# A change to a kernel

A Trainium2 kernel in raw Bass. Each change is traced through the code before it is run; then its result is given, and at the end why.

## The inputs

From the reference program:

~~~python
D_MODEL = 1024
BATCH = 1
SEQ = 2048
DEPTH = 1
MIX_WIDTH = D_MODEL
CONV_WIDTH = MIX_WIDTH // 2
CONV_GROUPS = 8
CONV_K = 3
GMLP_WIDTH = MIX_WIDTH - CONV_WIDTH
GMLP_HEADS = 8
GMLP_HEAD_DIM = GMLP_WIDTH // GMLP_HEADS
CHUNK = 128
IN_COLS = 3 * CONV_WIDTH + 2 * GMLP_WIDTH
MEM_LEN = 256
XA_HEADS = 4
XA_HEAD_DIM = D_MODEL // XA_HEADS
N_GROUPS = 4
EXPERTS_PER_GROUP = 8
N_EXPERTS = N_GROUPS * EXPERTS_PER_GROUP
TOP_K = 2
D_EXPERT = D_MODEL // 2
MOE_BLOCK = 128
EPS = 1e-6
kernel_name = "hymba_conv_gmlp_hmoe_layer"
_drawn_inputs = setup_inputs
def setup_inputs(seed: int = 0) -> dict:
    key = jax.random.key(seed)
    ks = jax.random.split(key, 32)
    f32 = jnp.float32
    def nrm(k, shape, fan_in):
        return jax.random.normal(k, shape, f32) * (fan_in ** -0.5)
    def gain(k, shape):
        return 1.0 + 0.01 * jax.random.normal(k, shape, f32)
    L = DEPTH
    return {
        "x": jax.random.normal(ks[0], (BATCH, SEQ, D_MODEL), f32),
        "mem": jax.random.normal(ks[1], (BATCH, MEM_LEN, D_MODEL), f32),
        "g_mix": gain(ks[2], (L, D_MODEL)),
        "w_in": nrm(ks[3], (L, D_MODEL, IN_COLS), D_MODEL),
        "conv_w": nrm(ks[4], (L, CONV_K, CONV_WIDTH), CONV_K),
        "g_v": gain(ks[5], (L, GMLP_WIDTH)),
        "w_s": nrm(ks[6], (L, GMLP_HEADS, CHUNK, CHUNK), CHUNK),
        "b_s": gain(ks[7], (L, GMLP_HEADS, CHUNK)),
        "g_out_conv": gain(ks[8], (L, CONV_WIDTH)),
        "g_out_gmlp": gain(ks[9], (L, GMLP_WIDTH)),
        "w_out": nrm(ks[10], (L, MIX_WIDTH, D_MODEL), MIX_WIDTH),
        "g_xattn": gain(ks[11], (L, D_MODEL)),
        "g_mem": gain(ks[12], (L, D_MODEL)),
        "w_q": nrm(ks[13], (L, D_MODEL, D_MODEL), D_MODEL),
        "w_k": nrm(ks[14], (L, D_MODEL, D_MODEL), D_MODEL),
        "w_v": nrm(ks[15], (L, D_MODEL, D_MODEL), D_MODEL),
        "w_o": nrm(ks[16], (L, D_MODEL, D_MODEL), D_MODEL),
        "g_ffn": gain(ks[17], (L, D_MODEL)),
        "w_grp": nrm(ks[18], (L, D_MODEL, N_GROUPS), D_MODEL),
        "b_grp": 0.01 * jax.random.normal(ks[19], (L, N_GROUPS), f32),
        "w_rt": nrm(ks[20], (L, D_MODEL, N_EXPERTS), D_MODEL),
        "b_rt": 0.01 * jax.random.normal(ks[21], (L, N_EXPERTS), f32),
        "w_gate": nrm(ks[22], (L, N_EXPERTS, D_MODEL, D_EXPERT), D_MODEL),
        "w_up": nrm(ks[23], (L, N_EXPERTS, D_MODEL, D_EXPERT), D_MODEL),
        "w_down": nrm(ks[24], (L, N_EXPERTS, D_EXPERT, D_MODEL), D_EXPERT),
        "g_final": gain(ks[25], (D_MODEL,)),
    }
def setup_inputs(seed=0):
    import zlib
    import numpy as np
    out = dict(_drawn_inputs(seed))
    spreads = {}
    factors = {'g_mix': 3.029,
     'g_v': 8.0,
     'b_s': 5.682,
     'g_out_conv': 5.056,
     'g_out_gmlp': 4.956,
     'g_xattn': 8.0,
     'g_mem': 8.0,
     'g_ffn': 3.985,
     'b_grp': 5.406,
     'b_rt': 7.5,
     'g_final': 5.612}
    for name, (base, spread) in spreads.items():
        noise = np.random.default_rng([zlib.crc32(name.encode()), seed]).standard_normal(out[name].shape)
        drawn = base * np.exp(spread * noise) if base else spread * noise
        out[name] = __import__('jax').numpy.asarray(drawn.astype(out[name].dtype))
    for name, factor in factors.items():
        out[name] = (out[name] * factor).astype(out[name].dtype)
    return out
~~~

## The kernel

This version passes the check below. Parts that the changes do not touch are left out, as marked.

~~~python
from contextlib import ExitStack
import concourse.bass as bass
import concourse.mybir as mybir
import numpy as np
F32 = mybir.dt.float32
F32R = mybir.dt.float32r
BF16 = mybir.dt.bfloat16
I32 = mybir.dt.int32
U32 = mybir.dt.uint32
ALU = mybir.AluOpType
ACT = mybir.ActivationFunctionType
AX = mybir.AxisListType
P = 128
D = 1024
KD = D // P
SEQ = 2048
# ... lines 17 to 19 left out
HEADS = 8
# ... lines 21 to 23 left out
MEM = 256
XHEADS = 4
XDIM = D // XHEADS
GROUPS = 4
PER_GROUP = 8
EXPERTS = GROUPS * PER_GROUP
DE = 512
# ... lines 31 to 35 left out
SLOTS = SEQ * 2 // SLOT + EXPERTS - 1
# ... lines 37 to 43 left out
GAIN_ROWS = at
# ... lines 45 to 57 left out
    waits = [(semaphore, snap(engine, value)) for semaphore, value in waits]
    for semaphore, value in waits:
# ... lines 60 to 65 left out
class Kept:
    def __init__(self, nc, ctx):
# ... lines 68 to 70 left out
        self.cols = sb("gain_cols", [P, GAIN_ROWS])
        self.logits = sb("logits", [P, TILES, GROUPS + EXPERTS])
        self.bias = sb("router_bias", [P, GROUPS + EXPERTS])
# ... lines 74 to 82 left out
def setup(nc, keep, ins):
    with ExitStack() as ctx:
        rows = ctx.enter_context(nc.sbuf_tensor("gain_rows", [GAIN_ROWS, P], F32))
# ... lines 86 to 94 left out
        def _(sp):
            for name in COLS:
# ... lines 97 to 99 left out
                sp.dma_start(rows[COLS[name]:COLS[name] + n, :], src).then_inc(loaded, 16)
            sp.dma_start(keep.bias[:, 0:GROUPS], ins["b_grp"].broadcast_to((P, GROUPS))).then_inc(bias_in, 16)
            sp.dma_start(keep.bias[:, GROUPS:], ins["b_rt"].broadcast_to((P, EXPERTS))).then_inc(bias_in, 16)
# ... lines 103 to 111 left out
        def _(pe):
            pe.wait_ge(loaded, 16 * len(COLS))
            pe.wait_ge(ident_ready, 1)
            pe.transpose(ps[:, 0:GAIN_ROWS], rows[:], keep.ident[0:GAIN_ROWS, 0:GAIN_ROWS]).then_inc(turned, 1)
        @block.vector
        def _(dve):
            dve.wait_ge(turned, 1)
            dve.tensor_copy(keep.cols[:], ps[:, 0:GAIN_ROWS]).then_inc(kept, 1)
def mixer(nc, keep, ins, x1):
    UNITS = 4 + 4 * 4
# ... lines 122 to 124 left out
    col = lambda name, k: keep.cols[:, COLS[name] + k:COLS[name] + k + 1]
    with ExitStack() as ctx:
# ... lines 127 to 160 left out
        half = sb("neg_half", [P, HEADS])
        wo_in, wo_hi_done, wo_lo_done = sem("wo_in"), sem("wo_hi_done"), sem("wo_lo_done")
        raw_in = [sem(f"w_raw_in{b}") for b in range(2)]
# ... lines 164 to 196 left out
        def _(sp):
            def load_x(tiles, t):
                row = snap(sp, (tiles + t) * P)
                sp.wait_ge(xT_ps, tiles + t + 1)
                sp.dma_start(xin[:, t % 2], x[0, bass.ds(row, P), :]).then_inc(x_in[t % 2], 16)
            def load_unit(units, u):
                sp.wait_ge(hi_done, units + (u + 1))
                sp.wait_ge(lo_done, units + (u + 1))
                sp.dma_start(as_unit(w_raw, u), unit_source(u)).then_inc(raw_in[u % 2], 16)
            def step(i, last):
                units = snap(sp, i * UNITS)
                units_next = snap(sp, i * UNITS + UNITS)
                tiles = snap(sp, i * ST)
                tiles_next = snap(sp, i * ST + ST)
                for u in range(2, UNITS):
# ... lines 212 to 222 left out
                for t in range(ST):
                    row = snap(sp, (tiles + t) * P)
                    sp.dma_start(xres[:], x[0, bass.ds(row, P), :]).then_inc(res_in, 16)
# ... lines 226 to 233 left out
                    sp.dma_start(x1[bass.ds(row, P), :], xres[:]).then_inc(x1_out, 16)
# ... lines 235 to 249 left out
        def _(pool):
            def inverse_root(ss, out, n, ready, ms, done, k, ahead=0):
# ... lines 252 to 254 left out
                pool.tensor_tensor(out, out, half[:, 0:out.shape[-1]], ALU.pow).then_inc(done, 1)
# ... lines 256 to 286 left out
            pool.memset(half[:], -0.5).then_inc(pool_const, 1)
# ... lines 288 to 298 left out
        def _(act):
            def split_raw(out, uses16, u, k):
                act.wait_ge(raw_in[u % 2], uses16)
# ... lines 302 to 320 left out
            def step(i, last):
                units = snap(act, i * UNITS)
                units_next = snap(act, i * UNITS + UNITS)
                uses = snap(act, i * (UNITS * 8))
                uses_next = snap(act, i * (UNITS * 8) + UNITS * 8)
# ... lines 326 to 330 left out
                used = snap(act, i * UNITS + 2)
                for u in range(UNITS):
                    g, which = divmod(u - 4, 4)
                    if u + 2 < UNITS:
# ... lines 335 to 385 left out
        def _(dve):
# ... lines 387 to 396 left out
            def turn_x(tiles, t):
                dve.wait_ge(hT_hi_done, tiles + (t + 2))
                cols = slice(t * P, (t + 1) * P)
                dve.tensor_tensor(hT_lo[:, :, cols], bank[:, 2:4, :].rearrange("p b (k n) -> p (b k) n", n=P),
                                  f32(hT_hi[:, :, cols]), ALU.subtract).then_inc(hT_lo_done, 1)
# ... lines 402 to 404 left out
            def step(i, last):
                units = snap(dve, i * UNITS)
                units_next = snap(dve, i * UNITS + UNITS)
                used = snap(dve, i * UNITS + 2)
# ... lines 409 to 412 left out
                for u in range(UNITS):
                    g, which = divmod(u - 4, 4)
                    if u + 2 < UNITS:
# ... lines 416 to 521 left out
        def _(pe):
# ... lines 523 to 530 left out
            def step(i, last):
                units = snap(pe, i * UNITS)
# ... lines 533 to 539 left out
                for u in range(UNITS):
# ... lines 541 to 544 left out
                    if u < 4:
                        for kk in range(2):
                            for t in range(ST):
                                k, cols = 2 * u + kk, slice(t * P, (t + 1) * P)
                                mm = product(pe, bank[:, t], hT_hi[:, k, cols], hT_lo[:, k, cols],
# ... lines 550 to 570 left out
                def out_part(t, part):
                    cols = slice(t * P, (t + 1) * P)
# ... lines 573 to 575 left out
                    for c in range(4 * part, 4 * part + 4):
                        for n_half in range(2):
                            w = slice(n_half * 512, (n_half + 1) * 512)
                            mm = product(pe, bank[:, pair + n_half], yT_hi[:, c, cols], yT_lo[:, c, cols],
# ... lines 580 to 618 left out
def folding(nc, keep, ins, fold):
    MT = MEM // P
    DC = XDIM // P
    with ExitStack() as ctx:
# ... lines 623 to 625 left out
        raw = sb("fold_raw", [P, 2, 2048])
# ... lines 627 to 633 left out
        ssm, rm, half = sb("ssm", [P, MT]), sb("rm", [P, MT]), sb("fold_half", [P, MT])
# ... lines 635 to 643 left out
        col = lambda i: keep.cols[:, COLS["g_xattn"] + i:COLS["g_xattn"] + i + 1]
        mem_raw = raw[:, 1].rearrange("p (t n) -> p t n", t=MT)
# ... lines 646 to 651 left out
        def _(sp):
            sp.dma_start(mem_raw, ins["mem"][0].rearrange("(t p) n -> p t n", p=P)).then_inc(mem_in, 16)
            sp.dma_start(gain[:], ins["g_mem"].broadcast_to((P, D))).then_inc(mem_in, 16)
            by_k = lambda w, h: ins[w][0, :, bass.ds(h * XDIM, XDIM)].rearrange("(k p) n -> p k n", p=P)
            def load_k(h):
                sp.dma_start(raw[:, 0].rearrange("p (k n) -> p k n", k=KD), by_k("w_k", h)).then_inc(k_in, 16)
            def load_v(h):
                sp.dma_start(raw[:, 1].rearrange("p (k n) -> p k n", k=KD), by_k("w_v", h)).then_inc(v_in, 16)
# ... lines 660 to 662 left out
            def step(h, last):
                n = snap(sp, h + 1)
                sp.wait_ge(k_lo, n)
                sp.dma_start(raw[:, 0].rearrange("p (k n) -> p k n", k=KD), by_k("w_q", h)).then_inc(q_in, 16)
                sp.wait_ge(v_lo, n)
                sp.dma_start(raw[:, 1].rearrange("p (c n) -> p c n", c=DC),
                             ins["w_o"][0, bass.ds(h * XDIM, XDIM), :].rearrange("(c p) n -> p c n", p=P)).then_inc(o_in, 16)
# ... lines 670 to 676 left out
        def _(pool):
            pool.memset(half[:], -0.5).then_inc(half_set, 1)
# ... lines 679 to 682 left out
            pool.tensor_tensor(rm[:], rm[:], half[:], ALU.pow).then_inc(mem_r, 1)
        @block.scalar
        def _(act):
# ... lines 686 to 690 left out
            act.activation(w_hi[:, 0], raw[:, 0], ACT.Copy).then_inc(k_hi, 1)
            act.wait_ge(mem_ps, 1)
            act.activation(memT_hi[:], bank[:, 0:4].rearrange("p b (k n) -> p (b k) n", n=MEM), ACT.Copy).then_inc(mem_hi, 1)
            def split_k(h):
                act.wait_ge(k_in, snap(act, h * 16 + 16))
                act.wait_ge(a_ps, snap(act, h + 1))
                act.activation(w_hi[:, 0], raw[:, 0], ACT.Copy).then_inc(k_hi, 1)
            def split_v(h):
                act.wait_ge(v_in, snap(act, h * 16 + 16))
                act.wait_ge(b_ps, snap(act, h + 1))
                act.activation(w_hi[:, 1], raw[:, 1], ACT.Copy).then_inc(v_hi, 1)
            def step(h, last):
# ... lines 703 to 712 left out
                act.activation(w_hi[:, 1], raw[:, 1], ACT.Copy).then_inc(o_hi, 1)
# ... lines 714 to 716 left out
                for i in CHUNKS:
                    mm = act.activation(fold.a_hi[:, i, bass.ds(h * MEM, MEM)], bank[:, 4 + i // 2, (i % 2) * MEM:(i % 2 + 1) * MEM],
# ... lines 719 to 722 left out
                act.activation(fold.b_hi[:, bass.ds(h * MT, MT), :].rearrange("p m n -> p (m n)"),
# ... lines 724 to 729 left out
        def _(dve):
# ... lines 731 to 738 left out
            dve.tensor_tensor(w_lo[:, 0], raw[:, 0], f32(w_hi[:, 0]), ALU.subtract).then_inc(k_lo, 1)
# ... lines 740 to 745 left out
            def step(h, last):
# ... lines 747 to 750 left out
                low(w_lo[:, 1], raw[:, 1], w_hi[:, 1], o_hi, n, o_lo)
                if not last:
                    low(w_lo[:, 0], raw[:, 0], w_hi[:, 0], k_hi, snap(dve, h + 2), k_lo)
                for at, i in enumerate(CHUNKS):
                    here = bass.ds(h * MEM, MEM)
# ... lines 756 to 761 left out
                here = bass.ds(h * MT, MT)
                low(fold.b_lo[:, here, :].rearrange("p m n -> p (m n)"), bank[:, 0:4].rearrange("p b n -> p (b n)"),
                    fold.b_hi[:, here, :].rearrange("p m n -> p (m n)"), b_hi, n, b_lo)
                if not last:
                    low(w_lo[:, 1], raw[:, 1], w_hi[:, 1], v_hi, snap(dve, h + 2), v_lo)
            low(w_lo[:, 1], raw[:, 1], w_hi[:, 1], v_hi, 1, v_lo)
            heads(dve, step)
        @block.tensor
        def _(pe):
# ... lines 771 to 780 left out
            def step(h, last):
                n = snap(pe, h + 1)
                n16 = snap(pe, h * 16 + 16)
                def project(b, out, ready, done):
                    pe.wait_ge(ready, n)
                    for c in range(DC):
                        for k in range(KD):
                            cols = slice(c * P, (c + 1) * P)
                            mm = product(pe, bank[:, out, c * MEM:(c + 1) * MEM], wide(w_hi, b)[:, k, cols],
                                         wide(w_lo, b)[:, k, cols], memT_hi[:, k], memT_lo[:, k], k == 0, k == KD - 1)
# ... lines 791 to 795 left out
                for c in range(DC):
                    for k in range(KD):
                        mm = pe.transpose(bank[:, 2 * c + k // 4, (k % 4) * P:(k % 4 + 1) * P],
                                          wide(raw, 0)[:, k, c * P:(c + 1) * P], keep.ident[:])
# ... lines 800 to 804 left out
                for k in CHUNKS:
                    if k == 2:
                        pe.wait_ge(vT_l, n)
                    for c in range(DC):
                        cols = slice(c * D + k * P, c * D + (k + 1) * P)
                        mm = product(pe, bank[:, 4 + k // 2, (k % 2) * MEM:(k % 2 + 1) * MEM], w_hi[:, 0, cols], w_lo[:, 0, cols],
# ... lines 811 to 813 left out
                for t in range(MT):
                    for nh in range(2):
                        for c in range(DC):
                            cols = slice(c * D + nh * 512, c * D + (nh + 1) * 512)
                            mm = product(pe, bank[:, 2 * t + nh], vT_hi[:, c, t * P:(t + 1) * P], vT_lo[:, c, t * P:(t + 1) * P],
                                         w_hi[:, 1, cols], w_lo[:, 1, cols], c == 0, c == DC - 1)
                mm.then_inc(b_ps, 1)
            heads(pe, step)
def xattn(nc, keep, ins, fold, x1, x2, h3):
    with ExitStack() as ctx:
# ... lines 824 to 835 left out
        wr = sb("w_router", [P, KD, GROUPS + EXPERTS])
        ss1, rs1, ss3, r3, half = [sb(n, [P, 1]) for n in ("ss1", "rs1", "ss3", "r3", "att_half")]
# ... lines 838 to 848 left out
        W = GROUPS + EXPERTS
# ... lines 850 to 859 left out
        def _(sp):
# ... lines 861 to 863 left out
            def step(i):
                if has(i, 1):
                    row, n1, n2 = snap(sp, (i + 1) * P), snap(sp, i + 1), snap(sp, i + 2)
                    wait_apart(sp, sp_passed, (t1_ps, n1))
                    wait_apart(sp, sp_passed, (sq1, n2))
                    sp.dma_start(xa[:], x1[bass.ds(row, P), :]).then_inc(xa_in, 16)
                if has(i, -1):
                    row = snap(sp, (i - 1) * P)
                    stored = snap(sp, i * 16)
                    sp.dma_start(xb[:], x1[bass.ds(row, P), :]).then_inc(xb_in, 16)
                    sp.wait_ge(x2_done, snap(sp, i * 1))
                    sp.dma_start(x2[bass.ds(row, P), :], xb[:]).then_inc(x2_out, 16)
                    sp.wait_ge(h3_done, snap(sp, i + 1))
                    sp.dma_start(h3[bass.ds(row, P), :], h3_sb[:]).then_inc(h3_out, 16)
# ... lines 878 to 881 left out
        def _(pool):
            pool.memset(half[:], -0.5).then_inc(half_set, 1)
            pool.wait_ge(half_set, 1)
            def root1(j):
# ... lines 886 to 889 left out
                pool.tensor_tensor(rs1[:], rs1[:], half[:], ALU.pow).then_inc(ms1b, 1)
                wait_apart(pool, passed, (ms1b, n1))
                pool.tensor_scalar(rs1[:], rs1[:], float(XDIM) ** -0.5, None, ALU.mult).then_inc(r1_done, 1)
            def root3(j):
# ... lines 894 to 897 left out
                pool.tensor_tensor(r3[:], r3[:], half[:], ALU.pow).then_inc(r3_done, 1)
# ... lines 899 to 908 left out
        def _(act):
# ... lines 910 to 914 left out
            def exps(j):
# ... lines 916 to 919 left out
                for h in range(XHEADS):
                    cols = slice(h * MEM, (h + 1) * MEM)
                    e = act.activation(prob[:, cols], scored[:, cols], ACT.Exp, bias=shift[:, h:h + 1], scale=rs1[:],
# ... lines 923 to 955 left out
        def _(dve):
# ... lines 957 to 959 left out
            def keep_logits(j):
                dve.wait_ge(l_ps, snap(dve, j + 1))
                dve.tensor_copy(keep.logits[:, bass.ds(j, 1), :], scored[:, 0:W].unsqueeze(1)).then_inc(logit_done, 1)
# ... lines 963 to 1001 left out
            gain = keep.cols[:, COLS["g_ffn"]:COLS["g_ffn"] + KD]
# ... lines 1003 to 1007 left out
        def _(pe):
# ... lines 1009 to 1016 left out
            def times(out, a_hi, a_lo, b_hi, b_lo, done):
                for k in range(KD):
                    for nh in range(2):
                        cols = slice(nh * 512, (nh + 1) * 512)
                        mm = product(pe, out[:, cols], a_hi[:, k], a_lo[:, k], b_hi[:, k, cols], b_lo[:, k, cols],
                                     k == 0, k == KD - 1)
                mm.then_inc(done, 1)
            def turn3(j):
                pe.wait_ge(h3_done, snap(pe, j + 2))
                pe.wait_ge(pT_l, snap(pe, j + 3) if has(j, 1) else TILES + 1)
                turn(prob_ps, h3_sb, t3_ps)
            def route(j):
                pe.wait_ge(h3T_done, snap(pe, j + 3))
                pe.wait_ge(exp_done, snap(pe, j + 4) if has(j, 2) else TILES + 1)
                for k in range(KD):
                    mm = pe.matmul(scored[:, 0:W], h3T[:, k], wr[:, k], start=(k == 0), stop=(k == KD - 1))
                mm.then_inc(l_ps, 1)
            def step(i):
                if has(i, 0):
                    pe.wait_ge(xT_l, snap(pe, i + 2))
                    pe.wait_ge(exp_done, snap(pe, i + 1))
                    pe.wait_ge(logit_done, snap(pe, i + 1))
                    times(scored, xT_hi, xT_lo, fold.a_hi, fold.a_lo, s_ps)
                if has(i, 1):
                    turn1(i + 1)
                if has(i, -2):
                    turn3(i - 2)
                if has(i, -1):
                    pe.wait_ge(pT_l, snap(pe, i + 1))
                    if has(i, -2):
                        pe.wait_ge(x2_done, snap(pe, i - 1))
                    times(mixed, pT_hi, pT_lo, fold.b_hi, fold.b_lo, o_ps)
                if has(i, -2):
                    route(i - 2)
                if has(i, 0):
                    pe.wait_ge(prob_done, snap(pe, i + 1))
                    pe.wait_ge(pT_l, snap(pe, i + 1))
                    pe.wait_ge(h3T_done, snap(pe, i + 1))
                    turn(prob_ps, prob, p_ps)
            pe.sem_inc(p_ps, 1)
            pe.wait_ge(wr_ready, 1)
            turn1(0)
            steps(pe, step)
            pe.wait_ge(logit_done, TILES + 2)
            turn3(TILES - 1)
# ... lines 1062 to 1068 stand in the diff
        self.rows = sb("token_rows", [P, 2, TILES], U32)
        self.gates = sb("gates", [P, 2, TILES])
        self.plan = sb("plan", [1, 2, SLOTS + 1], I32)
        self.slots = sb("active_slots", [1, 1], I32)
GU, DN = KD, DE // P
UNITS = GU + DN
class Staged:
    def __init__(self, nc, ctx):
        sb = lambda n, d=F32: ctx.enter_context(nc.sbuf_tensor(n, [P, UNITS, 1024], d))
        self.raw, self.hi, self.lo = sb("moe_raw"), sb("moe_w_hi", F32R), sb("moe_w_lo", F32R)
def gate_up_source(ins, expert, k):
    return [ins[w][0, bass.ds(expert, 1), k * P:(k + 1) * P, :].rearrange("e p n -> (e p) n") for w in ("w_gate", "w_up")]
def routing(nc, keep, ins, routed, staged):
    W = GROUPS + EXPERTS
    S1 = SLOTS + 1
    PAIRS = 2 * TILES
    FAR = 3.0e38
    with ExitStack() as ctx:
        sb = lambda n, s, d=F32: ctx.enter_context(nc.sbuf_tensor(n, s, d))
        sem = semaphores(nc, ctx)
        bank = ctx.enter_context(nc.psum_tensor("route_ps", [P, 8, 512], F32))
        bias = keep.bias
        logits = keep.logits
        grp = sb("grp", [P, TILES, 8])
        grp_top, grp_at = sb("grp_top", [P, TILES, 8]), sb("grp_at", [P, TILES, 8], U32)
        grp_exp, grp_sum = sb("grp_exp", [P, TILES, GROUPS]), sb("grp_sum", [P, TILES])
        grp_id = sb("grp_id", [P, TILES])
        mask, far = sb("mask", [P, TILES, GROUPS]), sb("far", [P, TILES, GROUPS])
        inside = sb("inside", [P, TILES, EXPERTS])
        exp_top, exp_at = sb("exp_top", [P, TILES, 8]), sb("exp_at", [P, TILES, 8], U32)
        ids = sb("ids", [P, 2, TILES])
        gap, ratio, den = sb("gap", [P, TILES]), sb("ratio", [P, TILES]), sb("den", [P, TILES])
        chosen = sb("chosen", [P, 2, TILES, EXPERTS])
        both = sb("both", [P, TILES, EXPERTS], BF16)
        PAD_T = TILES // 2
        so_far = sb("so_far", [P, 2, PAD_T + TILES + 1, EXPERTS], BF16)
        last = (TILES - 1).bit_length() % 2
        picked = sb("picked", [P, 2, TILES, EXPERTS])
        before = sb("before", [P, TILES, EXPERTS])
        count_i, slots_i = sb("count_i", [P, EXPERTS], I32), sb("slots_i", [P, EXPERTS], I32)
        PAD_E = EXPERTS // 2
        held = sb("held", [P, 2, EXPERTS])
        sums = sb("held_sums", [P, 2, 2, PAD_E + EXPERTS])
        starts = sb("starts", [P, 2, EXPERTS])
# ... lines 1113 to 1117 left out
        iota_e = sb("iota_e", [P, EXPERTS])
# ... lines 1119 to 1122 left out
        slot = sb("slot", [S1, 3])
        ended, expert = sb("ended", [S1, 3, EXPERTS]), sb("slot_expert", [S1, 3])
        spans = sb("spans", [P, 2, EXPERTS])
        at_slot, at_sum = sb("at_slot", [S1, 2, 3, EXPERTS]), sb("at_sum", [S1, 2, 3])
        second, second_b = sb("second", [S1, 3]), sb("second_b", [S1, 3], BF16)
        row, words = sb("row_before", [S1, 1]), sb("words", [S1, 2])
        made, chain = sem("pool_made"), sem("route_chain")
        staged_in = [sem(f"staged_in{k}") for k in range(GU)]
# ... lines 1131 to 1137 left out
        def _(sp):
            for k in range(GU):
                for half, source in enumerate(gate_up_source(ins, 0, k)):
                    sp.dma_start(staged.raw[:, k, half * DE:(half + 1) * DE], source).then_inc(staged_in[k], 16)
        @block.gpsimd
        def _(pool):
            pool.iota(iota_e[:], pattern=[[1, EXPERTS]], base=0, channel_multiplier=0,
# ... lines 1145 to 1151 left out
            pool.iota(slot[:], pattern=[[1, 3]], base=-1, channel_multiplier=1,
# ... lines 1153 to 1157 left out
            pool.affine_select(out=earlier[:], in_=ones_b[:], compare_op=ALU.is_gt, fill=0.0, base=0,
                               pattern=[[1, P]], channel_multiplier=-1).then_inc(made, 1)
            for k in range(GU):
                pool.wait_ge(staged_hi, k + 1)
                pool.tensor_tensor(staged.lo[:, k], staged.raw[:, k], f32(staged.hi[:, k]), ALU.subtract).then_inc(staged_lo, 1)
        @block.scalar
        def _(act):
            for k in range(GU):
                if k == GU // 2:
                    act.wait_ge(grp_ready, 1)
                    act.activation(grp_exp[:], grp_exp[:], ACT.Exp).then_inc(grp_exped, 1)
                gain = keep.cols[:, COLS["g_ffn"] + k:COLS["g_ffn"] + k + 1]
                act.wait_ge(staged_in[k], 32)
                act.activation(staged.raw[:, k], staged.raw[:, k], ACT.Copy, scale=gain).then_inc(scaled, 1)
                act.wait_ge(scaled, k + 1)
                act.activation(staged.hi[:, k], staged.raw[:, k], ACT.Copy).then_inc(staged_hi, 1)
# ... lines 1174 to 1176 left out
        def _(pe):
# ... lines 1178 to 1180 left out
            pe.matmul(bank[:, 1, 0:EXPERTS], ones_b[:], so_far[:, last, PAD_T + TILES], start=True, stop=True)
# ... lines 1182 to 1189 left out
            pe.matmul(bank[0:S1, 3, 0:1], earlier[0:S1, 0:S1], second_b[:, 0:1], start=True, stop=True).then_inc(ordered, 1)
            pe.wait_ge(words_ready, 1)
            for k in range(2):
                mm = pe.transpose(bank[0:1, 4, k * S1:(k + 1) * S1], words[:, k:k + 1], keep.ident[0:S1, 0:S1])
            mm.then_inc(words_turned, 1)
        @block.vector
        def _(dve):
            steps = [0]
            def link(instruction):
                steps[0] += 1
                instruction.then_inc(chain, 1)
                dve.wait_ge(chain, steps[0])
# ... lines 1202 to 1235 left out
            for c in range(2):
                link(dve.tensor_tensor(chosen[:, c], bcast(iota_e[:], 1, (P, TILES, EXPERTS)),
                                       bcast(ids[:, c], 2, (P, TILES, EXPERTS)), ALU.is_equal))
# ... lines 1239 to 1256 left out
            copy(held[:, 1], bank[:, 1, 0:EXPERTS])
# ... lines 1258 to 1262 left out
            while step < EXPERTS:
                link(dve.tensor_tensor(sums[:, 1 - at, :, PAD_E:], sums[:, at, :, PAD_E:],
                                       sums[:, at, :, PAD_E - step:PAD_E + EXPERTS - step], ALU.add))
                at, step = 1 - at, 2 * step
            end = sums[:, at, 0, PAD_E:]
            link(dve.tensor_tensor(starts[:], sums[:, at, :, PAD_E:], held[:], ALU.subtract))
            link(dve.scalar_tensor_tensor(before[:], bcast(starts[:, 0], 1, (P, TILES, EXPERTS)), float(SLOT),
                                          bank[:, 0].rearrange("p (t e) -> p t e", e=EXPERTS), ALU.mult, ALU.add))
            flat2 = lambda tile: tile[:].rearrange("p c t e -> p (c t) e")
            flat_s = lambda tile: tile[:].rearrange("p c t -> p (c t)")
            for c in range(2):
                link(dve.tensor_tensor(picked[:, c], chosen[:, c], before[:], ALU.mult))
            link(dve.tensor_reduce(flat_s(dest), flat2(picked), AX.X, ALU.add))
            copy(dest_i[:], dest[:])
            link(dve.tensor_scalar(part_i[:, 0], dest_i[:], P - 1, None, ALU.bitwise_and))
            link(dve.tensor_scalar(part_i[:, 1], dest_i[:], 7, None, ALU.arith_shift_right))
            copy(part[:], part_i[:])
            col = lambda k: part[:, k].rearrange("p c t -> p (c t)")
            link(dve.tensor_tensor(place[:], bcast(iota_r[:], 1, (P, PAIRS, P)), bcast(col(0), 2, (P, PAIRS, P)), ALU.is_equal))
            link(dve.tensor_tensor(blocks[:, 0], bcast(iota_r[:, 0:LISTED], 1, (P, PAIRS, LISTED)),
                                   bcast(col(1), 2, (P, PAIRS, LISTED)), ALU.is_equal))
            link(dve.tensor_scalar(blocks[:, 1], blocks[:, 0], iota_p[:], None, ALU.mult))
            dve.tensor_tensor(blocks[:, 2], blocks[:, 0], bcast(iota_t[:], 2, (P, PAIRS, LISTED)), ALU.mult).then_inc(blocks_ready, 1)
            three = (S1, 3, EXPERTS)
            link(dve.tensor_tensor(ended[:], bcast(end[0:S1], 1, three), bcast(slot[:], 2, three), ALU.is_le))
            link(dve.tensor_reduce(expert[:], ended[:], AX.X, ALU.add))
            link(dve.tensor_scalar(expert[:], expert[:], float(EXPERTS - 1), None, ALU.min))
            link(dve.tensor_tensor(ended[:], bcast(iota_e[0:S1], 1, three), bcast(expert[:], 2, three), ALU.is_equal))
            link(dve.scalar_tensor_tensor(spans[:, 0], starts[:, 0], float(SLOT), held[:, 1], ALU.mult, ALU.add))
            link(dve.scalar_tensor_tensor(spans[:, 1], starts[:, 0], -float(SLOT), starts[:, 1], ALU.mult, ALU.add))
            for k in range(2):
                link(dve.tensor_tensor(at_slot[:, k], ended[:], bcast(spans[0:S1, k], 1, three), ALU.mult))
            link(dve.tensor_reduce(at_sum[:].rearrange("p k j -> p (k j)"), at_slot[:].rearrange("p k j e -> p (k j) e"), AX.X, ALU.add))
            link(dve.scalar_tensor_tensor(second[:], slot[:], -float(SLOT), at_sum[:, 0], ALU.mult, ALU.add))
            link(dve.tensor_scalar(second[:], second[:], float(P), None, ALU.is_gt))
            link(dve.scalar_tensor_tensor(second[:], slot[:], 0.0, second[:], ALU.is_ge, ALU.mult))
            dve.tensor_copy(second_b[:], second[:]).then_inc(second_ready, 1)
            link(dve.scalar_tensor_tensor(row[:], slot[:, 0:1], float(SLOT), at_sum[:, 1, 0:1], ALU.mult, ALU.add))
            link(dve.tensor_scalar(row[:], row[:], 0.0, float(2 * SEQ), ALU.max, ALU.min))
            link(dve.tensor_tensor(words[:, 0:1], end[0:S1, EXPERTS - 1:EXPERTS], slot[:, 1:2], ALU.is_gt))
            def field(k, bit, of):
                link(dve.scalar_tensor_tensor(words[:, k:k + 1], of, float(1 << bit), words[:, k:k + 1], ALU.mult, ALU.add))
            field(0, Routed.SECOND, second[:, 1:2])
            field(0, Routed.NEXT, second[:, 2:3])
            field(0, Routed.PREVIOUS, second[:, 0:1])
# ... lines 1308 to 1313 stand in the diff
                                     ALU.mult, ALU.add).then_inc(words_ready, 1)
            copy(routed.slots[:], end[0:1, EXPERTS - 1:EXPERTS])
            dve.wait_ge(listed, 1)
            copy(list_f[:], bank[:, 2, LISTED:2 * LISTED])
            link(dve.scalar_tensor_tensor(list_f[:], list_f[:], float(P), bank[:, 2, 0:LISTED], ALU.mult, ALU.add))
            copy(routed.tokens[:], list_f[:])
            link(dve.tensor_tensor(flat2(picked), flat2(chosen), bcast(spans[:, 1], 1, (P, PAIRS, EXPERTS)), ALU.mult))
            link(dve.tensor_reduce(flat_s(part_f), flat2(picked), AX.X, ALU.add))
            link(dve.tensor_tensor(dest[:], dest[:], part_f[:], ALU.add))
            copy(routed.rows[:], dest[:])
            dve.wait_ge(words_turned, 1)
            copy(routed.plan[:], bank[0:1, 4, 0:2 * S1].rearrange("p (k s) -> p k s", k=2))
def moe(nc, keep, ins, routed, staged, h3, y):
    EARLY = GU - 1
    ON_POOL = (GU + 1, GU + 3)
    w_down = ins["w_down"]
    raw, w_hi, w_lo = staged.raw, staged.hi, staged.lo
    with ExitStack() as ctx:
        sb = lambda n, s, d=F32: ctx.enter_context(nc.sbuf_tensor(n, s, d))
        sem = semaphores(nc, ctx)
        bank = ctx.enter_context(nc.psum_tensor("moe_ps", [P, 8, 512], F32))
        pair = lambda b: bank[:, b:b + 2].rearrange("p b n -> p (b n)")
        by_chunk = lambda ap: ap.rearrange("p (k n) -> p k n", n=P)
        index = [sb(f"token_index_{b}", [P, 1], U32) for b in "AB"]
        tokens = [sb(f"moe_x_{b}", [P, D]) for b in "AB"]
        xT_hi = [sb(f"moe_xT_hi_{b}", [P, KD, P], F32R) for b in "AB"]
        xT_lo = [sb(f"moe_xT_lo_{b}", [P, KD, P], F32R) for b in "AB"]
        silu = [sb(f"silu_{b}", [P, DE]) for b in "AB"]
        hid = [sb(f"hidden_{b}", [P, DE]) for b in "AB"]
        hT_hi = [sb(f"hidT_hi_{b}", [P, DN, P], F32R) for b in "AB"]
        hT_lo = [sb(f"hidT_lo_{b}", [P, DN, P], F32R) for b in "AB"]
        y_sb = [sb(f"y_sb_{b}", [P, D]) for b in "AB"]
        raw_in = [sem(f"moe_raw_in{b}") for b in range(UNITS)]
        hi_done, lo_dve, lo_pool = sem("moe_hi_done"), sem("moe_lo_dve"), sem("moe_lo_pool")
        gu_used, down_used = sem("gu_used"), sem("down_used")
        y_set, index_ready, pool_passed = sem("y_set"), [sem(f"index_ready_{b}") for b in "AB"], sem("moe_pool_passed")
        sp_passed = sem("moe_sp_passed")
        gathered = [sem(f"gathered_{b}") for b in "AB"]
        x_ps = [sem(f"x_ps_{b}") for b in "AB"]
        xT_h = [sem(f"moe_xT_h_{b}") for b in "AB"]
        xT_l = [sem(f"moe_xT_l_{b}") for b in "AB"]
        gu_ps, down_ps = sem("gu_ps"), sem("down_ps")
# ... lines 1356 to 1358 left out
        hT_h = [sem(f"hidT_h_{b}") for b in "AB"]
        hT_l = [sem(f"hidT_l_{b}") for b in "AB"]
        y_kept = [sem(f"y_kept_{b}") for b in "AB"]
        y_out = [sem(f"y_out_{b}") for b in "AB"]
        block = ctx.enter_context(nc.Block())
        gain = lambda k: keep.cols[:, COLS["g_ffn"] + k:COLS["g_ffn"] + k + 1]
        halves = lambda ap: ap.rearrange("p (h n) -> p h n", h=2)
        def word(engine, slot, k=0):
            return engine.value_load(routed.plan[0:1, k, bass.ds(slot, 1)], min_val=0, max_val=(1 << 24) - 1)
        def field(engine, of, first, width=1):
            return snap(engine, (of >> first) & ((1 << width) - 1))
        class Blocks:
            def __init__(self, engine, plan):
                self.has_b, self.next_b, self.had_b = (
                    field(engine, plan, f) for f in (Routed.SECOND, Routed.NEXT, Routed.PREVIOUS))
                self.before = field(engine, plan, Routed.ORDER, 6)
                self.here = snap(engine, self.before + self.had_b)
                self.next = snap(engine, self.here + self.has_b)
        def steps(engine, step):
            step(0, word(engine, 0))
            with engine.Fori(1, SLOTS) as i:
                plan = word(engine, i)
                with engine.If(field(engine, plan, Routed.ACTIVE) == 1):
                    step(i, plan)
        def behind(engine):
            slots = engine.value_load(routed.slots[0:1, 0:1], min_val=EXPERTS, max_val=SLOTS)
            return slots, word(engine, slots)
        def staging(u):
            return (GU + u) % UNITS
        def arrived(i, u):
            return i * 32 + 32
        def lows_of_dve(u):
            return sum(1 for v in range(u + 1) if v not in ON_POOL)
        def split(i, u):
            if u in ON_POOL:
                return lo_pool, i * len(ON_POOL) + (ON_POOL.index(u) + 1)
            return lo_dve, i * (UNITS - len(ON_POOL)) + (GU + lows_of_dve(u))
        @block.sync
        def _(sp):
            def load_gu(expert, k, b):
                for half, source in enumerate(gate_up_source(ins, expert, k)):
                    sp.dma_start(raw[:, b, half * DE:(half + 1) * DE], source).then_inc(raw_in[b], 16)
# ... lines 1401 to 1417 stand in the diff
            def gather(slot, b, count):
                pool.tensor_copy(index[b][:], routed.tokens[:, bass.ds(slot * 2 + b, 1)]).then_inc(index_ready[b], 1)
                wait_apart(pool, pool_passed, (index_ready[b], count))
                pool.indirect_dma_start(out=tokens[b][:], out_offset=None, in_=h3[:, :],
                                        in_offset=bass.IndirectOffsetOnAxis(ap=index[b][:, :1], axis=0)).then_inc(gathered[b], 16)
            def step(i, plan):
                blocks = Blocks(pool, plan)
                next_b, b_next = blocks.next_b, blocks.next
                wait_apart(pool, pool_passed, (x_ps[0], i + 1))
                gather(i + 1, 0, i + 2)
                with pool.If(next_b == 1):
                    wait_apart(pool, pool_passed, (x_ps[1], b_next))
                    gather(i + 1, 1, b_next)
                for u in ON_POOL:
                    pool.wait_ge(hi_done, snap(pool, i * UNITS + (GU + u + 1)))
                    pool.tensor_tensor(w_lo[:, u], raw[:, staging(u)], f32(w_hi[:, u]), ALU.subtract).then_inc(lo_pool, 1)
                if not isinstance(i, int):
                    store(i, blocks, plan)
            def store(i, blocks, plan):
                row = field(pool, plan, Routed.ROW, 13).with_bounds(min_val=0, max_val=2 * SEQ)
                wait_apart(pool, pool_passed, (y_out[0], i * 16))
                wait_apart(pool, pool_passed, (y_out[1], blocks.before * 16))
                wait_apart(pool, pool_passed, (y_kept[0], i + 1))
                pool.dma_start(y[bass.ds(row, P), :], y_sb[0][:]).then_inc(y_out[0], 16)
                with pool.If(blocks.had_b == 1):
                    wait_apart(pool, pool_passed, (y_kept[1], blocks.before + 1))
                    pool.dma_start(y[bass.ds(row + P, P), :], y_sb[1][:]).then_inc(y_out[1], 16)
            gather(0, 0, 1)
            with pool.If(field(pool, word(pool, 0), Routed.SECOND) == 1):
                gather(0, 1, 1)
            for b in range(2):
                pool.memset(y_sb[b][:], 0.0).then_inc(y_set, 1)
            pool.wait_ge(y_set, 2)
            for b in range(2):
                pool.dma_start(y[2 * SEQ + b * P:2 * SEQ + (b + 1) * P, :], y_sb[b][:]).then_inc(y_out[b], 16)
            steps(pool, step)
            slots, plan = behind(pool)
            blocks = Blocks(pool, plan)
            store(slots, blocks, plan)
            wait_apart(pool, pool_passed, (y_out[0], slots * 16 + 16))
            wait_apart(pool, pool_passed, (y_out[1], blocks.here * 16))
        @block.tensor
        def _(pe):
# ... lines 1461 to 1464 left out
            def gate_up(i, b, last):
                for k in range(GU):
# ... lines 1467 to 1470 left out
                    for half in range(2):
                        cols = slice(half * DE, (half + 1) * DE)
                        mm = product(pe, bank[:, 2 + 2 * b + half], xT_hi[b][:, k], xT_lo[b][:, k],
                                     w_hi[:, k, cols], w_lo[:, k, cols], k == 0, k == GU - 1)
# ... lines 1475 to 1478 left out
            def down(i, b, last, final):
                for k in range(DN):
                    if b == 0:
                        semaphore, count = split(i - 1, GU + k) if not final else (
                            (lo_dve, i * (UNITS - len(ON_POOL)) + GU) if k % 2 == 0 else (lo_pool, i * len(ON_POOL)))
                        pe.wait_ge(semaphore, snap(pe, count))
                    for half in range(2):
                        cols = slice(half * 512, (half + 1) * 512)
                        mm = product(pe, bank[:, (0, 6)[b] + half], hT_hi[b][:, k], hT_lo[b][:, k],
                                     w_hi[:, GU + k, cols], w_lo[:, GU + k, cols], k == 0, k == DN - 1)
# ... lines 1489 to 1492 left out
            def turn_hidden(i, had_b, b_here):
# ... lines 1494 to 1496 left out
                with pe.If(had_b == 1):
                    turn(hid[1], bank[:, 5], hid_ps[1])
            def turn_tokens(slot, b_before, has_b, b_until):
                pe.wait_ge(gathered[0], snap(pe, slot * 16 + 16))
                pe.wait_ge(y_kept[1], snap(pe, b_before))
                turn(tokens[0], pair(6), x_ps[0])
                with pe.If(has_b == 1):
# ... lines 1504 to 1506 left out
            def finish(i, had_b, b_done, final=False):
# ... lines 1508 to 1510 left out
                with pe.If(had_b == 1):
# ... lines 1512 to 1515 left out
                with pe.Else():
                    down(i, 0, True, final)
            def step(i, plan):
# ... lines 1519 to 1526 left out
                with pe.If(has_b == 1):
# ... lines 1528 to 1532 left out
                with pe.Else():
# ... lines 1534 to 1541 left out
            turn_tokens(0, 1, field(pe, word(pe, 0), Routed.SECOND), 1)
# ... lines 1543 to 1548 left out
        def _(act):
            def high(i, u):
                b = staging(u)
                act.wait_ge(raw_in[b], snap(act, arrived(i, u)))
                if u < GU:
                    act.wait_ge(gu_used, snap(act, i * GU + (u + 1)))
                elif not isinstance(i, int):
                    act.wait_ge(down_used, snap(act, i * DN - (DN - 1 - (u - GU))))
                act.activation(w_hi[:, u], raw[:, b], ACT.Copy, scale=gain(u) if u < GU else 1.0).then_inc(hi_done, 1)
# ... lines 1558 to 1560 left out
            def turned_hidden(i, had_b, b_before):
                act.wait_ge(hid_ps[0], snap(act, i * 1))
                act.activation(hT_hi[0][:], by_chunk(bank[:, 4]), ACT.Copy).then_inc(hT_h[0], 1)
                with act.If(had_b == 1):
                    act.wait_ge(hid_ps[1], snap(act, b_before))
                    act.activation(hT_hi[1][:], by_chunk(bank[:, 5]), ACT.Copy).then_inc(hT_h[1], 1)
            def turned_tokens(slot, b, count):
                act.wait_ge(x_ps[b], snap(act, count))
                act.activation(xT_hi[b][:], by_chunk(pair((6, 4)[b])), ACT.Copy).then_inc(xT_h[b], 1)
            def turn_next(slot, next_b, b_next):
                turned_tokens(slot, 0, slot + 1)
                with act.If(next_b == 1):
                    turned_tokens(slot, 1, b_next + 1)
# ... lines 1574 to 1577 left out
            def results(i, blocks):
                with act.If(blocks.had_b == 1):
                    result(0, down_ps, blocks.before, i * 1)
                    result(1, down_used, i * DN, blocks.before)
                with act.Else():
                    result(0, down_used, i * DN, i * 1)
            def step(i, plan):
# ... lines 1585 to 1589 left out
                with act.If(has_b == 1):
# ... lines 1591 to 1593 left out
                    gate(i, 1, gu_used, i * GU + GU)
                with act.Else():
                    for u in range(EARLY):
                        high(i, u)
                    gate(i, 0, gu_used, i * GU + GU)
                turn_next(i + 1, blocks.next_b, blocks.next)
                for u in range(EARLY, UNITS):
# ... lines 1601 to 1603 left out
            act.sem_inc(hi_done, GU)
            act.sem_inc(y_kept[0], 1)
            act.sem_inc(y_kept[1], 1)
            turn_next(0, field(act, word(act, 0), Routed.SECOND), 1)
# ... lines 1608 to 1613 left out
        def _(dve):
            def low(i, u):
                b = staging(u)
                if u not in ON_POOL:
                    dve.wait_ge(hi_done, snap(dve, i * UNITS + (GU + u + 1)))
                    if u < GU:
                        dve.scalar_tensor_tensor(w_lo[:, u], raw[:, b], gain(u), f32(w_hi[:, u]),
                                                 ALU.mult, ALU.subtract).then_inc(lo_dve, 1)
                    else:
                        dve.tensor_tensor(w_lo[:, u], raw[:, b], f32(w_hi[:, u]), ALU.subtract).then_inc(lo_dve, 1)
# ... lines 1624 to 1629 left out
            def turned_hidden(i, had_b, b_before):
                dve.wait_ge(hT_h[0], snap(dve, i * 1))
                dve.tensor_tensor(hT_lo[0][:], by_chunk(bank[:, 4]), f32(hT_hi[0][:]), ALU.subtract).then_inc(hT_l[0], 1)
                with dve.If(had_b == 1):
                    dve.wait_ge(hT_h[1], snap(dve, b_before))
                    dve.tensor_tensor(hT_lo[1][:], by_chunk(bank[:, 5]), f32(hT_hi[1][:]), ALU.subtract).then_inc(hT_l[1], 1)
            def turned_tokens(slot, b, count):
                dve.wait_ge(xT_h[b], snap(dve, count))
                dve.tensor_tensor(xT_lo[b][:], by_chunk(pair((6, 4)[b])), f32(xT_hi[b][:]), ALU.subtract).then_inc(xT_l[b], 1)
            def turn_next(slot, next_b, b_next):
                turned_tokens(slot, 0, slot + 1)
                with dve.If(next_b == 1):
                    turned_tokens(slot, 1, b_next)
            def step(i, plan):
# ... lines 1644 to 1648 left out
                with dve.If(has_b == 1):
# ... lines 1650 to 1653 left out
                with dve.Else():
# ... lines 1655 to 1658 left out
                for u in range(EARLY, UNITS):
                    low(i, u)
            dve.sem_inc(lo_dve, GU)
# ... lines 1662 to 1664 left out
            turn_next(0, field(dve, word(dve, 0), Routed.SECOND), 1)
# ... lines 1666 to 1669 left out
def combine(nc, keep, ins, routed, x2, y, out):
    BUFS = 4
    STEPS = TILES // BUFS
    with ExitStack() as ctx:
# ... lines 1674 to 1681 left out
        ss, r, half = sb("final_ss", [P, BUFS]), sb("final_r", [P, BUFS]), sb("final_half", [P, 1])
# ... lines 1683 to 1699 left out
        def _(sp):
            def load(j, b):
                row = snap(sp, j * (BUFS * P) + b * P)
                sp.dma_start(xs[b][:], x2[bass.ds(row, P), :]).then_inc(x_in[b], 16)
            def step(j):
                for b in range(BUFS):
                    row = snap(sp, j * (BUFS * P) + b * P)
                    sp.wait_ge(scaled, snap(sp, j * BUFS + (b + 1)))
                    sp.dma_start(out[0, bass.ds(row, P), :], outs[b][:]).then_inc(stored[b], 16)
# ... lines 1709 to 1717 left out
        def _(pool):
            def gather(j, b):
                for c in range(2):
                    pool.tensor_copy(index[b][c][:], routed.rows[:, c, bass.ds(j * BUFS + b, 1)]).then_inc(index_ready, 1)
                wait_apart(pool, passed, (index_ready, j * (2 * BUFS) + (2 * b + 2)))
                for c in range(2):
                    pool.indirect_dma_start(out=ys[b][c][:], out_offset=None, in_=y[:, :],
                                            in_offset=bass.IndirectOffsetOnAxis(ap=index[b][c][:, :1], axis=0)).then_inc(y_in[b], 16)
            def step(j):
                for b in range(BUFS):
# ... lines 1728 to 1736 left out
                    pool.tensor_tensor(r[:, b:b + 1], r[:, b:b + 1], half[:], ALU.pow).then_inc(root_ready, 1)
            pool.memset(half[:], -0.5).then_inc(half_set, 1)
# ... lines 1739 to 1755 left out
        def _(dve):
            def step(j):
                for b in range(BUFS):
                    n = j * BUFS + (b + 1)
                    gate = lambda c: routed.gates[:, c, bass.ds(j * BUFS + b, 1)]
# ... lines 1761 to 1774 left out
def hybrid_layer_kernel(nc, out, **ins):
    dram = lambda name, rows: nc.dram_tensor(name, (rows, D), F32, kind="Internal").ap()
    x1, x2, h3 = dram("x1", SEQ), dram("x2", SEQ), dram("h3", SEQ)
    y = dram("y_rows", 2 * SEQ + SLOT)
    with ExitStack() as ctx:
# ... lines 1780 to 1785 left out
        routed = Routed(nc, ctx)
# ... lines 1787 to 1791 left out
_INS = ["x", "mem", "g_mix", "w_in", "conv_w", "g_v", "w_s", "b_s", "g_out_conv", "g_out_gmlp", "w_out",
        "g_xattn", "g_mem", "w_q", "w_k", "w_v", "w_o", "g_ffn", "w_grp", "b_grp", "w_rt", "b_rt",
        "w_gate", "w_up", "w_down", "g_final"]
# ... lines 1795 to 1809 left out
~~~

## The check

Each version is built for the chip and then run in the instruction-level simulator with its race detector on. The run must end, and the outputs must be finite and agree with the reference within bounds. A version can fail by a data race, a semaphore race, a deadlock, NaN or inf, wrong values, a read of memory that it has not written, or a refusal by the build. The simulator fills memory that was never written with NaN and refuses most reads of bytes that still belong to an earlier tile.

## Change 1, to the kernel above

~~~diff
--- before.py
+++ after.py
@@ -1062,7 +1062,7 @@
             route(TILES - 1)
 class Routed:
     ACTIVE, SECOND, NEXT, PREVIOUS, ORDER, ROW = 0, 1, 2, 3, 4, 10
-    EXPERT, FOLLOWING = 0, 5
+    EXPERT, FOLLOWING, GOES_ON = 0, 5, 10
     def __init__(self, nc, ctx):
         sb = lambda n, s, d=F32: ctx.enter_context(nc.sbuf_tensor(n, s, d))
         self.tokens = sb("block_tokens", [P, LISTED], U32)
@@ -1308,6 +1308,8 @@
             field(0, Routed.ROW, row[:])
             copy(words[:, 1:2], expert[:, 1:2])
             field(1, Routed.FOLLOWING, expert[:, 2:3])
+            link(dve.tensor_tensor(row[:], end[0:S1, EXPERTS - 1:EXPERTS], slot[:, 2:3], ALU.is_gt))
+            field(1, Routed.GOES_ON, row[:])
             link(dve.tensor_scalar(words[:, 0:1], words[:, 0:1], float(1 << Routed.ORDER), None, ALU.add))
             dve.wait_ge(ordered, 1)
             dve.scalar_tensor_tensor(words[:, 0:1], bank[0:S1, 3, 0:1], float(1 << Routed.ORDER), words[:, 0:1],
@@ -1401,17 +1403,25 @@
             def step(i, plan):
                 experts = word(sp, i, 1)
                 own, following = (field(sp, experts, f, 5) for f in (Routed.EXPERT, Routed.FOLLOWING))
-                for u in range(UNITS):
+                goes_on = field(sp, experts, Routed.GOES_ON)
+                def wait_free(u):
                     if not isinstance(i, int):
                         wait_apart(sp, sp_passed, split(i - 1, u))
-                    if u < GU:
-                        load_gu(following, u, staging(u))
-                    else:
-                        rows = slice((u - GU) * P, (u - GU + 1) * P)
-                        for half in range(2):
-                            cols = slice(half * 512, (half + 1) * 512)
-                            sp.dma_start(raw[:, staging(u), cols],
-                                         w_down[0, bass.ds(own, 1), rows, cols].rearrange("e p n -> (e p) n")).then_inc(raw_in[staging(u)], 16)
+                with sp.If(goes_on == 1):
+                    for k in range(GU):
+                        wait_free(k)
+                        load_gu(following, k, staging(k))
+                with sp.Else():
+                    for k in range(GU):
+                        wait_free(k)
+                        sp.sem_inc(raw_in[staging(k)], 32)
+                for k in range(DN):
+                    wait_free(GU + k)
+                    for half in range(2):
+                        cols = slice(half * 512, (half + 1) * 512)
+                        sp.dma_start(raw[:, staging(GU + k), cols],
+                                     w_down[0, bass.ds(own, 1), k * P:(k + 1) * P, cols].rearrange("e p n -> (e p) n")
+                                     ).then_inc(raw_in[staging(GU + k)], 16)
             steps(sp, step)
         @block.gpsimd
         def _(pool):
~~~

### Trace

1. The diff, hunk by hunk.
   - `Routed` gains the constant `GOES_ON = 10`, a bit position in plan word 1.
   - `routing`, vector queue: one `tensor_tensor` writes `row[:]` from `end[0:S1, EXPERTS - 1:EXPERTS]` and `slot[:, 2:3]`. One `field(1, Routed.GOES_ON, row[:])` rewrites `words[:, 1:2]`.
   - `moe`, sync queue: `goes_on` is extracted. The unit loop is split into a gate/up part under `If`, an `Else` with `sp.sem_inc(raw_in[staging(k)], 32)`, and a down part for every slot. Touched are `raw`, `raw_in`, and the waits on `split(i - 1, u)`.

2. Shapes and dtypes of the new vector instruction. `row` is `[S1, 1]`, `end[0:S1, 31:32]` is `[S1, 1]`, `slot[:, 2:3]` is `[S1, 1]`, all fp32 in SBUF and starting at partition 0. The existing line for `words[:, 0:1]` has the same form with `slot[:, 1:2]`. Both inputs start in quadrant 0, so the Vector hang condition for inputs in different quadrants is not met. The operands are legal.

3. Does the new write to `row` destroy a value still needed? `row` was last read by `field(0, Routed.ROW, row[:])`. `field` is wrapped in `link`, which increments `chain` and has the vector engine wait for it, so that read has completed. The new write also uses `link`, so the following `field` reads a finished `row`. The Trainium skill's Vector engine page says that same-engine read-after-write needs a semaphore, and `link` supplies it. No later printed line reads `row`.

4. Do the bits collide? Word 1 is expert (0..31) plus following times 32 (at most 992), which ends below 1024. Bit 10 adds 1024, so the maximum is 2047. This is exact in fp32, and below `(1 << 24) - 1` in `word`. `EXPERT` and `FOLLOWING` are masked to 5 bits, so they are unchanged. ROW at bit 10 belongs to word 0, so the equal number is harmless.

5. Is the bit complete before the plan is transposed? Both new links precede the instruction carrying `.then_inc(words_ready, 1)`, and PE transposes `words` after `pe.wait_ge(words_ready, 1)`. The bit is therefore written and landed in time, and the int copy to `routed.plan` follows `words_turned`.

6. Meaning of the bit. `slot` has base -1, step 1 and channel multiplier 1, so row s holds s-1, s, s+1. GOES_ON at s is `end > s + 1`, with `end` the total number of slots. The builder bounds in `behind` give at least 32 slots. For total 40: slot 0 tests 40 > 1, true; slot 20 tests 40 > 21, true; slot 39 tests 40 > 40, false. At the maximum `SLOTS`, slot SLOTS-1 also gives false. Hence `Else` runs exactly once, in the last active slot, never at slot 0.

7. Buffer mapping after the split. With GU 8, DN 4, UNITS 12, `staging(u)` gives 8..11 for u 0..3, 0..3 for u 4..7, and 4..7 for u 8..11. The new down loop uses `staging(GU + k)` and row block k, equal to the old `(u - GU) * P`. The order over units is unchanged. Each unit keeps one buffer and one semaphore.

8. Counts on `raw_in`. `arrived(i, u)` is i*32+32. Each `If` trip posts two DMAs of 16 per unit, so 32. Slot 0 reaches 32, slot 20 reaches 672. With total 40 the `Else` at 39 adds 32 at once, from 1248 to 1280, and scalar `high(39, u)` waits for 39*32+32 = 1280. No wait starves.

9. Can the bare increment meet a wait early, or mix with DMA increments still arriving? `wait_free(k)` comes first and waits on `split(38, k)`. That low part for slot 38 waited on `hi_done` for the same unit, and `high(38, k)` waited on `raw_in` at 1248. All DMA increments of earlier slots have therefore arrived and been consumed. For k = 0 the chain is through `lo_dve`. Unit 9 and unit 11 are on the pool and are down units, handled by `lo_pool` in `split` as before. The increment is ordered after the older waits, and it alone can satisfy the last one.

10. Is `wait_apart` safe in a branch? Its body is partly left out. Pool already calls it under `with pool.If(...)` with `pool_passed`, and inside `Fori`, so a branch-dependent use is not new in kind. Both SP branches make the same eight calls with the same targets in any case, leaving any running count equal at the join.

11. What do scalar and vector read in the last slot? `high(39, u)` for u below 8 reads `raw[:, staging(u)]` with no fresh load. Slot 38 loaded these buffers, and nothing in `moe` rewrites `raw` in place: the gain goes into `w_hi` through `scale`, and `low` writes `w_lo`. The bytes are written and finite, and that DMA was ordered through count 1248. No one writes them concurrently.

12. Are those `w_hi` and `w_lo` gate/up values ever used? `high(i, u)` waits on `gu_used` at i*GU+u+1, so it overwrites after gate/up of slot i, for slot i+1. For i = 39 there is no slot 40 under `ACTIVE`, and the tail after the loop needs only the down product, whose weights still load on every slot. The values are unused.

13. Operand checks on the increment. `sem_inc` with an immediate of 8 is used on `hi_done` and `lo_dve`; 32 is also a multiple of 16, matching the skill's DMA page. Whether the builder objects to an engine increment on a DMA semaphore is not settled by the printed lines; the skill states no such prohibition. `If`/`Else` inside `Fori` and `If` occurs on other engines.

14. Weighing. Counts, order, bits and data all hold. The riskiest access is the stale read of `raw` in the last slot together with `sp.sem_inc(raw_in[staging(k)], 32)`; `wait_free(k)` before the increment closes it, through `split(i - 1, k)`. The remaining doubt is a semaphore finding over mixed incrementers. The forecast is a pass.

Verdict before the run: it passes the check (chance of passing: 83 in 100).

### Result

The version passed the check.

## Why change 1 passed

A near version failed with a semaphore race:

~~~text
SemaphoreRace: Activation (I-10225) waits for semaphore $108 moe_raw_in8 >= 1024, which can be met by SP (I-7360) (incremented it to 1008), SP (I-7361) (incremented it to 1024) and also by SP (I-7433) (incremented it to 1056): on hardware the wait may pass after either.
~~~

From that version to this one:

~~~diff
--- before.py
+++ after.py
@@ -1414,4 +1414,5 @@
                 with sp.Else():
                     for k in range(GU):
+                        wait_free(k)
                         sp.sem_inc(raw_in[staging(k)], 32)
                 for k in range(DN):
~~~

The version passed. The easiest place to break was the last active slot, where no next load exists and `sp.sem_inc(raw_in[staging(k)], 32)` stands in for two DMAs of 16.

The near version differs only by lacking `wait_free(k)` before that increment. In its message `moe_raw_in8` is `staging(0)`, and 1024 is `arrived(31, 0)`. I-7360 and I-7361 take the count to 1008 and 1024. They are likely slot 31's two gate/up DMAs. I-7433 (to 1056) is likely the bare increment of slot 32. Unordered, it could land at 992 and make 1024 while the load is in flight.

With `wait_free(0)`, SP first waits for `split(31, 0)` on `lo_dve`. Vector posts that count only after its wait on `hi_done`, and scalar's `high(31, 0)` raises `hi_done` only after the 1024 wait. The increment therefore comes after the old wait. The same chain covers k 1 to 7.

The deciding rule comes from the message: a wait must not be one that different increments can meet. The skill's DMA page gives the chip side, since only the full count from the DMA's own engines means its data landed. In the last slot `raw` still holds finite old weights, and no printed gate/up product follows to use them.

The trace in hindsight. The forecast was right. Step 9 decided it: `wait_free(k)` comes first, and its chain through `lo_dve`, `hi_done` and the `raw_in` wait orders the bare increment. The near version's message confirms that exact risk, in slots 31 and 32 rather than the example's 38 and 39.

Step 10 rested on the partly left-out body of `wait_apart`. Step 12 rested partly on left-out tail lines for the claim that the last weights are unused. The pass settles, for the simulator and builder, step 13's doubt about an engine increment of 32 on a DMA semaphore and step 14's doubt about mixed incrementers. It leaves behaviour on the chip unproved.

To carry over. When a skipped DMA is replaced by a plain semaphore increment, check that the increment is ordered after the consumer's previous wait on that semaphore or after the increments which that wait counted, because otherwise it can fill the count of a load still in flight.
